# A change to a kernel

A Trainium2 kernel in raw Bass. Each change is traced through the code before it is run; then its result is given, and at the end why.

## The inputs

From the reference program:

~~~python
D_MODEL = 2048
BATCH = 1
SEQ = 256
DEPTH = 1
ATT_HEAD_DIM = 128
ATT_HEADS_PER_GROUP = 8
DILATION_GROUPS = ((128, 1), (512, 4), (2048, 16))
N_ATT_GROUPS = len(DILATION_GROUPS)
ATT_GROUP_WIDTH = ATT_HEADS_PER_GROUP * ATT_HEAD_DIM
ROPE_DIM = ATT_HEAD_DIM // 4
ROPE_THETA = 500000.0
ATT_BLOCK = 128
RET_HEADS = 8
RET_QK_DIM = D_MODEL // 16
RET_V_DIM = 2 * RET_QK_DIM
RET_CHUNK = 128
RET_ROT_BASE = 10000.0
N_EXPERT_GROUPS = 4
EXPERTS_PER_GROUP = 8
N_EXPERTS = N_EXPERT_GROUPS * EXPERTS_PER_GROUP
TOP_K = 2
EXPERT_HIDDEN = D_MODEL // 4
MOE_BLOCK = 128
ALPHA = (2.0 * DEPTH) ** 0.25
BETA = (8.0 * DEPTH) ** -0.25
LN_EPS = 1e-5
NEG_INF = -1e30
IN_SPLITS = (N_ATT_GROUPS * ATT_GROUP_WIDTH,) * 3 + (RET_HEADS * RET_QK_DIM,) * 2 + (RET_HEADS * RET_V_DIM,) * 2 + (D_MODEL,) * 2
IN_WIDTH = sum(IN_SPLITS)
kernel_name = "hybrid_dilated_attn_retention_hmoe_deepnorm"
_drawn_inputs = setup_inputs
def setup_inputs(seed: int = 0) -> dict:
    key = jax.random.key(seed)
    ks = jax.random.split(key, 17)
    f32 = jnp.float32
    L, D = DEPTH, D_MODEL
    nrm = lambda k, shape, scale: jax.random.normal(k, shape, f32) * scale
    return {
        "x": nrm(ks[0], (BATCH, SEQ, D), 1.0),
        "positions": jnp.broadcast_to(jnp.arange(SEQ, dtype=jnp.int32), (BATCH, SEQ)),
        "w_in": nrm(ks[1], (L, D, IN_WIDTH), D ** -0.5),
        "w_branch_attn": nrm(ks[2], (L, ATT_GROUP_WIDTH, D), ATT_GROUP_WIDTH ** -0.5),
        "w_branch_ret": nrm(ks[3], (L, RET_HEADS * RET_V_DIM, D), (RET_HEADS * RET_V_DIM) ** -0.5),
        "w_out": nrm(ks[4], (L, D, D), BETA * D ** -0.5),
        "ln1_scale": 1.0 + nrm(ks[5], (L, D), 0.02),
        "ln1_bias": nrm(ks[6], (L, D), 0.02),
        "w_group_router": nrm(ks[7], (L, D, N_EXPERT_GROUPS), D ** -0.5),
        "b_group_router": nrm(ks[8], (L, N_EXPERT_GROUPS), 0.01),
        "w_expert_router": nrm(ks[9], (L, N_EXPERT_GROUPS, D, EXPERTS_PER_GROUP), D ** -0.5),
        "b_expert_router": nrm(ks[10], (L, N_EXPERT_GROUPS, EXPERTS_PER_GROUP), 0.01),
        "w_expert_gate": nrm(ks[11], (L, N_EXPERTS, D, EXPERT_HIDDEN), D ** -0.5),
        "w_expert_up": nrm(ks[12], (L, N_EXPERTS, D, EXPERT_HIDDEN), D ** -0.5),
        "w_expert_down": nrm(ks[13], (L, N_EXPERTS, EXPERT_HIDDEN, D), BETA * EXPERT_HIDDEN ** -0.5),
        "ln2_scale": 1.0 + nrm(ks[14], (L, D), 0.02),
        "ln2_bias": nrm(ks[15], (L, D), 0.02),
    }
def setup_inputs(seed=0):
    import zlib
    import numpy as np
    out = dict(_drawn_inputs(seed))
    spreads = {}
    factors = {'b_group_router': 18.636, 'b_expert_router': 8.0, 'ln2_scale': 7.768, 'ln2_bias': 7.664}
    for name, (base, spread) in spreads.items():
        noise = np.random.default_rng([zlib.crc32(name.encode()), seed]).standard_normal(out[name].shape)
        drawn = base * np.exp(spread * noise) if base else spread * noise
        out[name] = __import__('jax').numpy.asarray(drawn.astype(out[name].dtype))
    for name, factor in factors.items():
        out[name] = (out[name] * factor).astype(out[name].dtype)
    return out
~~~

## The kernel

This version passes the check below. Parts that the changes do not touch are left out, as marked.

~~~python
import math
from contextlib import ExitStack
import numpy as np
import concourse.bass as bass
from concourse import mybir
F32 = mybir.dt.float32
F32R = mybir.dt.float32r
I32 = mybir.dt.int32
U32 = mybir.dt.uint32
ALU = mybir.AluOpType
ACT = mybir.ActivationFunctionType
AX_X = mybir.AxisListType.X
P = 128
SEQ = 256
TOK = SEQ // P
D = 2048
KD = D // P
CH = 512
DH = 128
# ... lines 20 to 22 left out
HH = HEADS // 2
# ... lines 24 to 28 left out
NE, NGRP, EPG = 32, 4, 8
HID = 512
KH = HID // P
ROWS = 32
QD = P // ROWS
QC = D // QD
ASSIGN = SEQ * 2
MORE = ASSIGN // ROWS
ALPHA = 2.0 ** 0.25
# ... lines 38 to 59 left out
RING = 4
# ... lines 61 to 79 left out
OUT = 4 * TPC
T2 = 2 * TILES
T3 = T2 + BR
T4 = T3 + OUT
# ... lines 84 to 97 left out
KQ = 8
# ... lines 99 to 101 left out
QS = KD // KQ
# ... lines 103 to 110 left out
    at = place(kind, k)
# ... lines 112 to 128 left out
CLASSES = 4
CM = SEQ // CLASSES
ROW_KEYS = SEQ + (NG - 1) * CM
KEYS = TOK * ROW_KEYS
# ... lines 133 to 137 left out
C_QS = C_TRI + P
C_KS = C_QS + 2 * TOK * HH
C_MASK = C_KS + 2 * TOK * HH
C_END = C_MASK + KEYS
R_IOTA = 0
# ... lines 143 to 145 left out
R_P = R_E + NE
R_ROW = R_P + 1
R_ID = R_ROW + 1
R_END = R_ID + P
def constants():
    t = np.arange(P)
    first = np.zeros((P, C_END), np.float32)
# ... lines 153 to 184 left out
def build(nc, x, positions, w_in, w_branch_attn, w_branch_ret, w_out, ln1_scale, ln1_bias,
# ... lines 186 to 189 left out
    def at(name, kb, shape, dtype=F32):
        return nc.alloc_sbuf_tensor_at(name, [P, *shape], dtype, offset=base + int(kb * KB) // 32 * 32)
# ... lines 192 to 200 left out
    QT = at("QT", 96, [NG, HH, SEQ])
    KTT = at("KTT", 108, [NG, HH, SEQ])
    VA = at("VA", 120, [TOK, CH])
    VC = at("VC", 124, [CLASSES, CH])
    QRT = at("QRT", 132, [HH, SEQ])
    KRT = at("KRT", 136, [HH, SEQ])
# ... lines 207 to 211 left out
    NAT = at("NAT", 180, [TOK, CH])
    TH = at("TH", 184, [TOK, CH])
    SM = at("SM", 188, [KEYS])
    PT = at("PT", 192.5, [KEYS])
# ... lines 216 to 218 left out
    ON = at("ON", 203.2, [TOK, DH])
# ... lines 220 to 226 left out
    RS = at("RS", 206.85, [TOK])
    EPS = at("EPS", 207.75, [TOK])
    BST = at("BST", 206.9, [TOK, 6])
    MV = at("MV", 206.95, [TOK, 2])
# ... lines 231 to 244 left out
    MT = at("MT", 164, [KD, SEQ])
    MH = at("MH", 0, [KD, SEQ], F32R)
    ML = at("ML", 16, [KD, SEQ], F32R)
    Z = at("Z", 180, [TOK, D])
# ... lines 249 to 252 left out
    ZN = Z
    ZACC = at("ZACC", 0, [TOK, D])
    WT0 = [at(f"WT0_{c}", kb, [8 * CH]) for c, kb in enumerate((0, 24))]
    RC = at("RC", 196, [R_END])
    WR = at("WR", 199.75, [KD, NGRP + NE])
    WST = at("WST", 188, [4, NGRP, 4 * EPG])
    WSG = at("WSG", 190, [4, 4 * NGRP])
    WRB = at("WRB", 190.25, [KD, NGRP + NE])
    LSN = at("LSN", 192.55, [2, KD])
    RCC = at("RCC", 192.7, [2, NGRP + NE])
    LSB = at("LSB", 202.05, [2, KD])
    BR_B = at("BR_B", 202.2, [NGRP + NE])
# ... lines 265 to 274 stand in the diff
    VE1 = at("VE1", 202.65, [TOK])
    RSTD1 = at("RSTD1", 202.7, [TOK])
# ... lines 277 to 300 left out
    LATER = at("LATER", 41, [2, TOK, NE])
    AC = small("AC", [TOK, NE])
    CUM = small("CUM", [TOK, NE])
# ... lines 304 to 317 left out
    XE = at("XE", 16, [2, KD, ROWS])
# ... lines 319 to 329 left out
    DIAG = at("DIAG", 40, [2, 2 * TOK, P])
# ... lines 331 to 354 left out
    TOKV = at("TOKV", 202, [TOK])
# ... lines 356 to 361 left out
    OB = at("OB", 112, [TOK, D])
    LNC = at("LNC", 128, [2, QC])
    LZ = at("LZ", 132, [QC])
    PS = ctx.enter_context(nc.psum_tensor("PS", [P, 8, CH], F32))
    S0, S1, S2, TB = 4, 5, 6, 7
    PL = 2 * P
    PST, PNS = 0, NE
    def sem(name):
        return ctx.enter_context(nc.semaphore(name))
    raw_landed = [sem(f"raw_landed{i}") for i in range(RAWS)]
    hi_done, lo_done, tile_used = sem("hi_done"), sem("lo_done"), sem("tile_used")
# ... lines 373 to 398 left out
    z_norm = sem("z_norm")
    placed, diag_ready, row_sums, row_read = sem("placed"), sem("diag_ready"), sem("row_sums"), sem("row_read")
    g_max, g_exp, v_diff, v_exp, assigned, counted, val_ready, row_done, table_ready = (
        sem("g_max"), sem("g_exp"), sem("v_diff"), sem("v_exp"), sem("assigned"), sem("counted"),
# ... lines 403 to 409 stand in the diff
    tanh_done, h_ready, h_turned, ht_ready = sem("tanh_done"), sem("h_ready"), sem("h_turned"), sem("ht_ready")
    y_act, y_dve, g_ready, spread, added = (sem("y_act"), sem("y_dve"), sem("g_ready"),
                                            sem("spread"), sem("added"))
    t_landed = [sem(f"t_landed{c}") for c in range(2)]
# ... lines 414 to 427 left out
    out_slots = out.rearrange("b s (q c) -> (b s q) c", c=QC)
# ... lines 429 to 440 left out
    def load_tile(eng, tile, src):
        if tile >= RAWS:
            eng.wait_ge(tile_used, tile - RAWS + 1 + RING)
        eng.dma_start(RAW[:, tile % RAWS], src).then_inc(raw_landed[tile % RAWS], 16)
    def split_high(act, tile, i):
        act.wait_ge(raw_landed[tile % RAWS], tile // RAWS * 16 + 16)
        act.wait_ge(tile_used, tile + 1)
        act.activation(WH[:, i % RING], RAW[:, tile % RAWS], ACT.Copy).then_inc(hi_done, 1)
# ... lines 449 to 452 left out
    def multiply_last(pe, tile, i, high, low, k0, bank):
        pe.wait_ge(lo_done, tile + RING + 1)
        for t in range(TOK):
            for j in range(KT):
                hs, ls = (s[:, k0 + j, t * P:(t + 1) * P] for s in (high, low))
                wh, wl = WH[:, i % RING, j], WL[:, tile % RAWS, j]
                pe.matmul(PS[:, bank + t], hs, wh, start=False, stop=False)
                pe.matmul(PS[:, bank + t], hs, wl, start=False, stop=False)
                mm = pe.matmul(PS[:, bank + t], ls, wh, start=False, stop=j == KT - 1)
            mm.then_inc((half_summed, tile_used)[t], 1)
    def multiply_tile(pe, tile, i, high, low, k0, bank, first, last):
        pe.wait_ge(lo_done, tile + RING + 1)
        for j in range(KT):
            for t in range(TOK):
                hs, ls = (s[:, k0 + j, t * P:(t + 1) * P] for s in (high, low))
                wh, wl = WH[:, i % RING, j], WL[:, tile % RAWS, j]
                end = last and j == KT - 1
                pe.matmul(PS[:, bank + t], hs, wh, start=first and j == 0, stop=False)
                pe.matmul(PS[:, bank + t], hs, wl, start=False, stop=False)
                mm = pe.matmul(PS[:, bank + t], ls, wh, start=False, stop=end)
        mm.then_inc(tile_used, 1)
        return mm
    GU_BANK, HT_BANK, Y_BANK, XE_BANK, SPREAD = 0, 1, 2, 3, 4
# ... lines 476 to 485 stand in the diff
    @block.sync
    def _(sp):
# ... lines 488 to 495 left out
        sp.sem_inc(lo_done, RING)
        sp.sem_inc(w_landed[place(2, 0) % PAIRS][0], 16)
# ... lines 498 to 522 left out
        def load_second(item, k):
            sp.wait_ge(gu_used, item * GU + 2)
            for c in range(2):
                load_block(1, k, item, c)
        def load_down(item, k):
            q = place(2, k) % PAIRS
            sp.wait_ge(gu_used, item * GU + 2 * GU)
            sp.dma_start(W[q][:].rearrange("p u n -> p (u n)"), whole_down[:, bass.ds(item, 1), :]
                         .rearrange("p e d -> p (e d)")).then_inc(w_landed[q][0], 16)
        def load_router(m):
            if m == 0:
                sp.wait_ge(tile_used, T2 + RING)
# ... lines 535 to 553 left out
        for n in range(BR):
# ... lines 555 to 558 left out
            if n in EARLY:
                if n == 30:
                    sp.wait_ge(y_read, 4)
                else:
                    sp.wait_ge(tile_used, T2 + RING)
                kind, e, c = EARLY[n]
                load_block(kind, e, e, c)
        def load_apart(c, j0, j1):
            cols = slice(j0 * HID, j1 * HID)
            sp.dma_start(WT0[c][:, cols], (gate_w, up_w)[c][:, 0, 1, cols]).then_inc(t_landed[c], 16)
        for n in range(OUT):
            j, i = divmod(n, TPC)
            load_tile(sp, T3 + n, w_o_k[:, KT * i:KT * i + KT, j * CH:(j + 1) * CH])
            if n == 27:
                load_apart(1, 4, 8)
            if n == 12:
                sp.wait_ge(m_low, KD)
# ... lines 576 to 579 left out
            if n == 11:
                sp.wait_ge(m_turned, 8)
                sp.dma_start(RC[:], route_consts).then_inc(rc_landed, 16)
            if n in LATE:
                if n == 12:
# ... lines 585 to 599 stand in the diff
        for v, row in ((ln1_scale, 0), (ln1_bias, KD)):
            sp.dma_start(LN1R[row:row + KD], v.rearrange("l (r n) -> (l r) n", n=P)).then_inc(s1_landed, 16)
        q = place(1, 1) % PAIRS
        for part in range(4):
            if part < 3:
                sp.wait_ge(gu_part, part + 1)
            else:
                sp.wait_ge(gu_used, GU + 2)
# ... lines 608 to 613 left out
        sp.wait_ge(gu_used, 2 * GU)
# ... lines 615 to 636 left out
        sp.wait_ge(gu_used, (NE - 1) * GU)
# ... lines 638 to 642 left out
        sp.wait_ge(gu_used, (NE - 1) * GU + 2)
        for c in range(2):
            load_last(0, NE - 1, c)
        sp.wait_ge(gu_used, NE * GU)
# ... lines 647 to 681 left out
    def _(pe):
        ident = CST[:, C_ID:C_ID + P]
        pe.sem_inc(gu_used, GU)
        pe.sem_inc(d_used, UNITS - GU)
        def keep_busy(bank, count, left, right):
            for _ in range(count):
                pe.matmul(PS[:, bank], left, right, start=True, stop=True)
# ... lines 689 to 691 left out
        def turn_x(b):
            if b == 0:
                pe.wait_ge(x_first, 16)
            elif b == 1 or b % 2 == 0:
# ... lines 696 to 698 left out
            for k in (2 * b, 2 * b + 1):
                for t in range(TOK):
                    c0 = (k % 2) * SEQ + t * P
                    mm = pe.transpose(PS[:, 2 + b % X_BANKS, c0:c0 + P], XN[:, t, k * P:(k + 1) * P], ident)
# ... lines 703 to 705 left out
        keep_busy(0, 1, SM[:, 0:P], SM[:, P:P + CH])
# ... lines 707 to 711 left out
        def att_scores(half, h):
            pe.wait_ge(turn_read, half * NT + turn_index("chunk", 2 * NG - 1, 1) + 2)
            if h:
# ... lines 715 to 720 stand in the diff
                        own = slice(u * P + c * CM, u * P + (c + 1) * CM)
                        mm = pe.matmul(PS[c * CM:(c + 1) * CM, S0 + u, c0:c0 + CM], QT[:, g, h, own], KTT[:, g, h, own],
                                       start=True, stop=True)
            mm.then_inc(scored, 1)
        def att_turn(half, h):
            pe.wait_ge(exped, half * HH + h + 1)
            for n in range(KEYS // P):
                u, col = divmod(n, ROW_KEYS // P)
                mm = pe.transpose(PS[:, S0 + u, col * P:(col + 1) * P], SM[:, n * P:(n + 1) * P], ident)
            mm.then_inc(p_turned, 1)
        def att_values(half, h):
            pe.wait_ge(pt_act, half * HH + h + 1)
            pe.wait_ge(pt_dve, half * HH + h + 1)
            chunk_read(half, 3 * NG - 1)
            pe.wait_ge(v_moved, 16 * V_MOVES * (half + 1))
# ... lines 736 to 746 stand in the diff
            pe.wait_ge(turn_read, half * NT + turn_index("chunk", 3 * NG + 1, 1) + 2)
            if h == 0:
                pe.wait_ge(o_norm, half * HH + HH)
            else:
                pe.wait_ge(r_masked, half * HH + h)
            pe.matmul(PS[:, S0, 0:SEQ], KRT[:, h, 0:P], QRT[:, h, :], start=True, stop=True)
            pe.matmul(PS[:, S0, SEQ:SEQ + P], KRT[:, h, P:SEQ], QRT[:, h, P:SEQ], start=True,
                      stop=True).then_inc(r_scored, 1)
        def ret_values(half, h):
# ... lines 756 to 759 left out
            for t in range(TOK):
                for k in range(t + 1):
                    c0 = t * P if k == 0 else SEQ
                    mm = pe.matmul(PS[:, S1, t * RV:(t + 1) * RV], ST[:, c0:c0 + P],
# ... lines 764 to 775 left out
        def turn(half, n, kind, a, t):
            bank = turn_bank(kind, a, t)
            pe.wait_ge(turn_read, half * NT + n + (0 if bank == S0 else 1))
# ... lines 779 to 846 left out
        rid = RC[:, R_ID:R_ID + P]
# ... lines 848 to 866 left out
        for n in range(OUT):
# ... lines 868 to 896 left out
            if n == CC_AT:
                pe.wait_ge(zt_read, TOK)
                pe.matmul(PS[:, 6, 0:2 * NR], RC[:, R_ONE:R_ONE + P], RCC[:].rearrange("p m n -> p (m n)"),
# ... lines 900 to 902 left out
        upper, ones = RC[:, R_U:R_U + P], RC[:, R_ONE:R_ONE + P]
# ... lines 904 to 908 left out
        keep_busy(2, FILL, rid, RC[:, R_IOTA:R_IOTA + CH])
        pe.wait_ge(members, 1)
        pe.matmul(PS[:, 6, 0:2 * TOK], upper, AC[:, :, 0:2], start=True, stop=False)
        pe.matmul(PS[:, 6, 2:2 * TOK], ones, AC[:, 0, 0:2], start=False, stop=True).then_inc(ranked, 1)
# ... lines 913 to 918 left out
        def count_rows():
            pe.matmul(PS[:, 7, PST:PST + NE], ones, CUM[:, 0], start=True, stop=True)
            pe.matmul(PS[:, 7, PNS:PNS + NE], ones, AC[:, 0], start=True, stop=False)
# ... lines 922 to 955 stand in the diff
                    pe.wait_ge(w_landed[pair_q][m], 16 * ALL_LOADS[pair_q][m])
                elif m == 0:
# ... lines 958 to 970 stand in the diff
                    if isinstance(item, int) and item == 1 and q == 1 and m == 0:
                        w, at_j = (W11, j) if j < 2 else (w, j - 2)
                    mm = pe.matmul(PS[c0:c0 + ROWS, gu_bank(item)], rows[:, k, 0:ROWS],
                                   w[:, at_j * HID:(at_j + 1) * HID], start=k < 2, stop=k >= KD - 2)
                if last and q == 1 and j == 3:
# ... lines 976 to 988 stand in the diff
            for b in range(KH):
                mm = pe.transpose(PS[:, HT_BANK, b * ROWS:(b + 1) * ROWS],
                                  HB[0:ROWS].rearrange("p (c b) -> p b c", b=KH)[:, b],
                                  RC[0:ROWS, R_ID:R_ID + ROWS])
            mm.then_inc(h_turned, 1)
        def turn_hidden_more(item):
            pe.wait_ge(h_ready, item + 1)
            for b in range(KH):
                mm = pe.matmul(PS[:, HT_BANK, b * ROWS:(b + 1) * ROWS],
                               HB[0:ROWS].rearrange("p (c b) -> p b c", b=KH)[:, b],
                               RC[0:ROWS, R_ID:R_ID + ROWS], start=True, stop=True)
            mm.then_inc(h_turned, 1)
        def down(item, k4, blocks, first=False, halves=False, more=False):
            pair_q = MORE_PAIRS[2] if more else LAST_PLACES[2, item] if halves else place(2, k4) % PAIRS
            for b in blocks:
                if b == 0:
                    pe.wait_ge(ht_ready, item + 1)
                    if not first:
# ... lines 1007 to 1013 left out
                elif b == 0:
                    pe.wait_ge(w_landed[pair_q][0], item * 12 + (16 * loads_until(2, k4, (0, 1, 2)) - 12 * k4))
# ... lines 1016 to 1048 left out
        def gather_sums():
            pe.wait_ge(xe_stored, NE * QS)
# ... lines 1051 to 1066 left out
        def spread_rows(item, t, gs=GS, by_pairs=False):
# ... lines 1068 to 1072 left out
            for part, y in ((0, YH), (1, YL)):
                if t == 0 and part == 1:
                    pe.wait_ge(y_dve, item + 1)
                for m in range(QD):
                    if by_pairs and part == 0 and m % 2 == 0:
                        pe.wait_ge(added, item * 4 + 2 * t + 1 + m // 2)
                    rows = slice(m * ROWS, (m + 1) * ROWS)
# ... lines 1080 to 1083 left out
        def take(item):
            return XE[:, item % 2]
# ... lines 1086 to 1112 left out
        def spread_compact(v):
# ... lines 1114 to 1116 left out
                pe.wait_ge(ln2_low, 1)
                pe.wait_ge(y_dve, NE - 1)
            each = ROW1[LN2_AT].rearrange("p j c -> p (j c)")[:, 0:QD * P:QD]
# ... lines 1120 to 1133 stand in the diff
        pe.wait_ge(diag_ready, 1)
        for f in range(2):
            pe.matmul(PS[:, 6 + f], ones, DIAG[:, f].rearrange("p a n -> p (a n)"), start=True,
                      stop=True).then_inc(row_sums, 1)
        turn_rows(2)
        down(0, 0, range(KH), first=True)
        pe.wait_ge(h_ready, 2)
        gate_up(2, 2, 0, take(0))
        turn_hidden(1)
        gather(3)
        gate_up(2, 2, 1, take(0))
        turn_rows(3)
# ... lines 1146 to 1149 left out
        pe.matmul(PS[0:1, 6, 0:MORE], VAL[:, 0:1], rid[:, 0:MORE], start=True, stop=True)
        pe.matmul(PS[0:1, 6, MORE:MORE + 1], VAL[:, 1:2], rid[:, 0:1], start=True,
# ... lines 1152 to 1174 left out
        for i in range(NE - 7, NE - 4):
            ahead(i, i % PAIRS)
            pe.wait_ge(h_ready, i + 3)
            gate_up(i + 3, (i + 3) % PAIRS, 0, take((i + 1) % 2))
            turn_hidden(i + 2)
        spread_rows(NE - 4, 0)
        gather(NE - 1)
        gate_up(NE - 2, 2, 1, take(0))
        turn_rows(NE - 1)
# ... lines 1184 to 1190 left out
        spread_rows(NE - 3, 1, GS29, by_pairs=True)
        down(NE - 2, 2, (2, 3), halves=True)
        pe.wait_ge(xe_stored, NE * QS)
# ... lines 1194 to 1205 stand in the diff
        pe.wait_ge(lnc_ready, 2)
        keep_busy(Y_BANK, LAST_FILL, rid, ZACC[:, 0, 0:CH])
        turn_hidden(NE - 1)
# ... lines 1209 to 1211 left out
        with pe.If(n_more > 0):
# ... lines 1213 to 1217 left out
            with pe.Fori(0, MORE) as i:
                with pe.If(i < n_more):
                    pe.wait_ge(y_dve, i + NE)
                    gather(i + NE)
                    turn_rows(i + NE)
                    for q in range(QS):
                        gate_up(i + NE, 0, q, take(0), more=True)
                    turn_hidden_more(i + NE)
                    down(i + NE, 0, range(KH), more=True)
# ... lines 1227 to 1232 left out
    def _(act):
        act.sem_inc(tile_used, RING)
        act.sem_inc(sums_read, 1)
        act.sem_inc(turn_read, 1)
        def high_x(b):
            act.wait_ge(x_turned, b + 1)
            act.activation(XH[:, 2 * b:2 * b + 2].rearrange("p k n -> p (k n)"), PS[:, 2 + b % X_BANKS],
                           ACT.Copy).then_inc(x_high, 1)
        def read_chunk(half, c):
            kind, g, _, _ = CHUNKS[c]
            act.wait_ge(tile_used, half * TILES + TPC * (c + 1) + RING)
            src = PS[:, pair(half, c):pair(half, c) + 2]
            if c in NATS:
# ... lines 1246 to 1252 left out
                if kind in ("qr", "kr"):
                    c0 = (C_QS if kind == "qr" else C_KS) + half * TOK * HH
                    for t in range(TOK):
                        for h in range(HH):
                            at_s = c0 + t * HH + h
                            last = act.activation(NAT[:, t, h * DH:(h + 1) * DH], PS[:, pair(half, c) + t, h * DH:(h + 1) * DH],
                                                  ACT.Copy, scale=CST[:, at_s:at_s + 1])
                    last.then_inc(nat_ready, 1)
                else:
                    act.activation(NAT[:], src, ACT.Copy).then_inc(nat_ready, 1)
            elif kind == "va" and g == 0:
                act.activation(VA[:], src, ACT.Copy).then_inc(sums_read, 1)
            elif kind == "va":
                act.wait_ge(r_norm, half * HH)
                act.activation(VS[:, g - 1], src, ACT.Copy).then_inc(sums_read, 1)
            elif kind == "vr":
                act.activation(VR[:, g], src, ACT.Copy).then_inc(sums_read, 1)
            else:
                dst = GT[:, half:half + 1, g // 2, :, (g % 2) * CH:(g % 2 + 1) * CH]
                act.activation(dst.rearrange("p o t n -> p (o t) n"), src, ACT.Tanh,
                               scale=0.5).then_inc(sums_read, 1)
        def read_turn(half, n, kind, a, t):
# ... lines 1275 to 1278 left out
            else:
                kd, g, _, _ = CHUNKS[a]
                buf = {"qa": QT[:, g], "ka": KTT[:, g], "qr": QRT, "kr": KRT}[kd]
# ... lines 1282 to 1287 left out
            act.activation(dst, src, ACT.Copy).then_inc(turn_read, 1)
# ... lines 1289 to 1294 left out
        def att_pt(half, h):
            act.wait_ge(p_turned, half * HH + h + 1)
            act.activation(PT[:, ROW_KEYS:KEYS], PS[:, S1, 0:ROW_KEYS], ACT.Copy).then_inc(pt_act, 1)
        def ret_read(half, h):
            act.wait_ge(r_turned, half * HH + h + 1)
            act.activation(RT[:, half * 2 * HH + 2 * h:half * 2 * HH + 2 * h + 2].rearrange("p f n -> p (f n)"), PS[:, S2],
                           ACT.Copy).then_inc(r_read, 1)
        def branch_high(q):
            for k in (2 * q, 2 * q + 1):
                high, src = (OH[:, k], OT[:, k]) if k < HEADS else (RH[:, k - HEADS], RT[:, k - HEADS])
                act.activation(high, src, ACT.Copy).then_inc(b_high, 1)
# ... lines 1306 to 1334 left out
        def read_merged(j, t):
            act.wait_ge(m_turned, TOK * j + t + 1)
            act.activation(MT[:, 4 * j:4 * j + 4, t * P:(t + 1) * P],
                           PS[:, S0 + t].rearrange("p (b n) -> p b n", b=4),
                           ACT.Copy, scale=0.5).then_inc(m_read, 1)
        def merged_high(q):
            for k in (2 * q, 2 * q + 1):
                act.activation(MH[:, k], MT[:, k], ACT.Copy).then_inc(m_high, 1)
# ... lines 1343 to 1353 left out
        act.wait_ge(tile_used, T3 - NA + RING)
        act.wait_ge(m_read, 3 * TOK)
        merged_high(M_PAIRS[-1])
        for n in range(OUT):
# ... lines 1358 to 1364 left out
            if n in Z_COPY:
# ... lines 1366 to 1368 left out
                for t in range(TOK):
                    act.activation(ZTJ[t][:], PS[:, 6 + t], ACT.Copy).then_inc(zt_read, 1)
        act.wait_ge(zt_turned, 3 * TOK + 1)
        act.activation(ZT3[:, 0], PS[:, 6], ACT.Copy).then_inc(zt_read, 1)
        act.wait_ge(z_half, 1)
        act.activation(ZT3[:, 1, 0:2 * P], PS[:, 7, 0:2 * P], ACT.Copy).then_inc(zt_half, 1)
        act.wait_ge(zt_turned, 3 * TOK + 2)
        act.activation(ZT3[:, 1, 2 * P:4 * P], PS[:, 3, 2 * P:4 * P], ACT.Copy).then_inc(zt_read, 1)
        act.wait_ge(nmr_ready, 1)
        for t in range(TOK):
            act.activation(ZN[:, t], Z[:, t], ACT.Identity, bias=NMR[:, t:t + 1],
                           scale=RSTD1[:, t:t + 1]).then_inc(z_norm, 1)
# ... lines 1381 to 1384 left out
        def odd_copy(item):
            act.wait_ge(gu_used, item * GU + 2 * GU + (2 if isinstance(item, int) and item == 0 else 0))
            act.activation(GB[0:ROWS], PS[2 * ROWS:3 * ROWS, gu_bank(item)], ACT.Copy)
            act.activation(UB[0:ROWS], PS[3 * ROWS:4 * ROWS, gu_bank(item)], ACT.Copy).then_inc(odd_copied, 1)
        def hidden_tanh(item):
            act.wait_ge(h_summed, item + 1)
# ... lines 1391 to 1407 stand in the diff
            act.wait_ge(h_turned, item + 1)
            act.activation(HT[:].rearrange("p b n -> p (b n)"), PS[:, HT_BANK, 0:KH * ROWS],
                           ACT.Copy).then_inc(ht_ready, 1)
        def y_high(item, w=WROW):
            act.wait_ge(d_used, (item + 2) * (UNITS - GU))
            act.wait_ge(w_ready, item + 1)
            if not isinstance(item, int) or item:
                act.wait_ge(spread, item * 4)
            act.activation(YH[:], PS[:, Y_BANK], ACT.Copy, scale=w[:, 0:1]).then_inc(y_act, 1)
        def ahead(item, buf):
            hidden_copy(item)
            rows_copy(item + 2)
            odd_copy(item + 1)
# ... lines 1421 to 1430 stand in the diff
        with act.Fori(0, NE // 2 - 2) as i:
            ahead(2 * i + 1, 1)
            ahead(2 * i + 2, 0)
        act.wait_ge(s2_landed, 32)
        act.activation(LN2H[LN2_AT], LN2[LN2_AT], ACT.Copy).then_inc(ln2_high, 1)
        hidden_copy(NE - 3)
        rows_copy(NE - 1)
        odd_copy(NE - 2)
        hidden_tanh(NE - 2)
        rows_scaled(NE - 1, 1)
# ... lines 1441 to 1443 left out
        for v in range(2):
            act.wait_ge(lnc_spread, v + 1)
            act.activation(LNC[:, v], PS[:, Y_BANK], ACT.Copy).then_inc(lnc_ready, 1)
        act.wait_ge(gu_used, (NE + 1) * GU)
        act.activation(GB[0:ROWS], PS[2 * ROWS:3 * ROWS, GU_BANK], ACT.Copy).then_inc(gate_copied, 1)
        act.activation(UB[0:ROWS], PS[3 * ROWS:4 * ROWS, GU_BANK], ACT.Copy).then_inc(odd_copied, 1)
        act.wait_ge(tanh_ready, 1)
        act.activation(TG[0:ROWS], GSUM_H[0:ROWS], ACT.Tanh, scale=0.5).then_inc(tanh_done, 1)
# ... lines 1452 to 1464 left out
    def _(dve):
# ... lines 1466 to 1509 left out
        def rotate(half, c, step):
# ... lines 1511 to 1515 left out
            def rows(tab, a, b):
# ... lines 1517 to 1533 left out
        def att_mask(half, h):
# ... lines 1535 to 1537 left out
            for u in range(TOK):
                cols = slice(u * ROW_KEYS, (u + 1) * ROW_KEYS)
                dve.tensor_tensor_reduce(SM[:, cols], PS[:, S0 + u, 0:ROW_KEYS],
# ... lines 1541 to 1544 left out
        def att_pt(half, h):
            dve.wait_ge(p_turned, half * HH + h + 1)
            dve.tensor_copy(PT[:, 0:ROW_KEYS], PS[:, S0, 0:ROW_KEYS]).then_inc(pt_dve, 1)
            dve.reciprocal(RS[:], SUM[:])
# ... lines 1549 to 1555 stand in the diff
            tri = CST[:, C_TRI:C_TRI + P]
            dve.tensor_tensor(ST[:, 0:P], PS[:, S0, 0:P], tri, ALU.mult)
            dve.tensor_copy(ST[:, P:SEQ], PS[:, S0, P:SEQ])
            dve.tensor_tensor(ST[:, SEQ:SEQ + P], PS[:, S0, SEQ:SEQ + P], tri, ALU.mult).then_inc(r_masked, 1)
        def ret_norm(half, h):
# ... lines 1561 to 1564 left out
            for t in range(TOK):
                last = dve.bn_aggr(MV[:, t], BST[:, t])
            last.then_inc(r_stats, 1)
# ... lines 1568 to 1610 left out
        def gate_a(j):
            dve.wait_ge(tile_used, T2 + A_END[j] + 1 + RING)
            g = GT[:, j // 2, 0, :, (j % 2) * CH:(j % 2 + 1) * CH]
            dve.scalar_tensor_tensor(TH[:], g, 1.0, PS[:, 0:2], ALU.add, ALU.mult).then_inc(y_read, 1)
        def gate_b(j):
            dve.wait_ge(tile_used, T2 + R_END_AT[j] + 1 + RING)
# ... lines 1617 to 1658 left out
        def residual(j):
# ... lines 1660 to 1662 left out
            dve.wait_ge(tile_used, T3 + TPC * (j + 1) + RING)
# ... lines 1664 to 1689 left out
        for t in range(TOK):
            if t == 0:
                dve.wait_ge(half_summed, 1)
            else:
                dve.wait_ge(tile_used, T4 + RING)
# ... lines 1695 to 1746 left out
        dve.tensor_tensor(AC[:], A[:, 0], A[:, 1], ALU.add).then_inc(members, 1)
# ... lines 1748 to 1752 left out
        dve.drain()
        for t in range(TOK):
            last = dve.tensor_tensor(CUM[:, t], LATER[:, 0, 0], LATER[:, 0, 1], ALU.add)
# ... lines 1756 to 1766 stand in the diff
            for n in range(2):
                dve.tensor_tensor(PICK[:, n], src, A[:, n], ALU.mult)
            dve.drain()
# ... lines 1770 to 1772 left out
        places = PS[:, 1, PL:PL + TOK * NE].rearrange("p (t e) -> p t e", t=TOK)
        def select(at):
            for t in range(TOK):
                dve.tensor_scalar(SELF[:, t], RC[:, R_IOTA:R_IOTA + ROWS], at[:, 0, t:t + 1], None, ALU.is_equal)
            dve.drain()
            for t in range(TOK):
                dve.scalar_tensor_tensor(SEL[:, t], RC[:, R_IOTA:R_IOTA + ROWS], at[:, 1, t:t + 1],
                                         SELF[:, t], ALU.is_equal, ALU.add).then_inc(sel_ready, 1)
        def select_next(item):
            dve.drain()
            dve.wait_ge(gathered, item)
            dve.tensor_scalar(YD[:], YD[:], -float(ROWS), None, ALU.add)
            dve.drain()
            select(YD)
        dve.wait_ge(placed, 1)
        dve.wait_ge(counted, 1)
        dve.tensor_copy(START[:], PS[:, 7, PST:PST + NE])
# ... lines 1790 to 1806 left out
        dve.tensor_tensor(RANK[:], places, over_tiles(START), ALU.subtract)
# ... lines 1808 to 1841 left out
        for f, v in enumerate((YPOS, WT)):
            for n in range(2):
                for t in range(TOK):
                    last = dve.tensor_scalar(DIAG[:, f, TOK * n + t], ident, v[:, n, t:t + 1], None, ALU.mult)
        last.then_inc(diag_ready, 1)
# ... lines 1847 to 1880 left out
        def row_weights(item, wrow=WROW):
# ... lines 1882 to 1890 left out
        def row_tokens(item, gs=GS):
            dve.drain()
            dve.tensor_tensor(gs[:], HIT[:, 0], HIT[:, 1], ALU.add).then_inc(g_ready, 1)
        def y_low(item, w=WROW):
# ... lines 1895 to 1897 left out
        def add_rows(item, t):
            for n in range(2):
                dve.wait_ge(spread, item * 4 + (2 * t + n + 1))
                z = ZACC[:, t, n * 2 * QC:(n + 1) * 2 * QC].rearrange("p (m c) -> p m c", m=2)
                dve.tensor_tensor(z, PS[:, SPREAD + 2 * n:SPREAD + 2 * n + 2], z, ALU.add).then_inc(added, 1)
        def row_stats():
# ... lines 1904 to 1908 left out
            for t in range(TOK):
                last = dve.bn_aggr(MV2[:, t], BS2[:, t].rearrange("p j s -> p (j s)"))
            last.then_inc(d_stats, 1)
# ... lines 1912 to 1918 left out
        def scale_rows(j, run):
# ... lines 1920 to 1922 left out
            for t in range(TOK):
                last = dve.scalar_tensor_tensor(OB[:, t, cols], OB[:, t, cols], RSTD2[:, t:t + 1],
                                                PS[:, norm_bank(j) + 1], ALU.mult, ALU.add)
            last.then_inc(normed, 1)
# ... lines 1927 to 1929 left out
        def norm_base(j):
# ... lines 1931 to 1935 left out
            for t in range(TOK):
                last = dve.scalar_tensor_tensor(ZACC[:, t, cols], PS[:, norm_bank(j) + 1], ALPHA, ZACC[:, t, cols],
                                                ALU.mult, ALU.add)
            last.then_inc(based, 1)
# ... lines 1940 to 1942 left out
        for f, rows in enumerate((YPR, WTR)):
            dve.wait_ge(row_sums, f + 1)
            dve.tensor_copy(rows[:], PS[:, 6 + f]).then_inc(row_read, 1)
# ... lines 1946 to 1956 left out
        dve.sem_inc(added, 2)
# ... lines 1958 to 1982 left out
        for t in range(TOK):
            last = dve.tensor_scalar(TOKV[:, t:t + 1], RC[:, R_P:R_P + 1], float(QD),
                                     float(QD * (t * P - SEQ * QD)), ALU.mult, ALU.add)
        last.then_inc(slots_ready, 1)
# ... lines 1987 to 2026 left out
        with dve.If(n_more > 0):
# ... lines 2028 to 2030 left out
            dve.sem_inc(again, 1)
# ... lines 2032 to 2044 left out
            dve.sem_inc(z_more, 1)
# ... lines 2046 to 2050 left out
    def _(pool):
# ... lines 2052 to 2058 left out
        def move_values(half, g):
# ... lines 2060 to 2063 left out
            for t in range(TOK):
                rows = slice((g - 1) * CM + t * part, (g - 1) * CM + (t + 1) * part)
                pool.dma_start(VC[rows].rearrange("m r c -> m (r c)"), VS[:, g - 1, t]).then_inc(v_moved, 16)
# ... lines 2067 to 2089 left out
def kernel(**inputs):
# ... lines 2091 to 2096 left out
    first, route = constants()
# ... lines 2098 to 2105 left out
~~~

## The check

Each version is built for the chip and then run in the instruction-level simulator with its race detector on. The run must end, and the outputs must be finite and agree with the reference within bounds. A version can fail by a data race, a semaphore race, a deadlock, NaN or inf, wrong values, a read of memory that it has not written, or a refusal by the build. The simulator fills memory that was never written with NaN and refuses most reads of bytes that still belong to an earlier tile.

## Change 1, to the kernel above

~~~diff
--- before.py
+++ after.py
@@ -265,10 +265,8 @@
     SEL = at("SEL", 200.5, [TOK, ROWS])
     SELF = at("SELF", 201, [TOK, ROWS])
     XG = at("XG", 44, [QC])
-    XG0 = at("XG0", 176, [QC])
-    XG1 = at("XG1", 178, [QC])
     W11 = at("W11", 44, [2 * HID])
-    SEL1 = at("SEL1", 201.25, [TOK, ROWS])
+    SEL01 = at("SEL01", 200.5, [TOK, 2, ROWS])
     OVER = at("OVER", 43, [NE, SEQ // ROWS - 1])
     BS1 = at("BS1", 202.4, [TOK, 4, 6])
     MV1 = at("MV1", 202.6, [TOK, 2])
@@ -403,7 +401,7 @@
         sem("val_ready"), sem("row_done"), sem("table_ready"))
     sel_ready, gathered, xg_stored, xe_turned, xe_stored = (sem("sel_ready"), sem("gathered"), sem("xg_stored"),
                                                             sem("xe_turned"), sem("xe_stored"))
-    members, ranked, xe_first = sem("members"), sem("ranked"), sem("xe_first")
+    members, ranked, xe_first, first_turned = sem("members"), sem("ranked"), sem("xe_first"), sem("first_turned")
     w_landed = [[sem(f"w_landed{q}_{c}") for c in range(2)] for q in range(PAIRS)]
     gu_used, d_used, w_ready = sem("gu_used"), sem("d_used"), sem("w_ready")
     odd_copied, h_summed = sem("odd_copied"), sem("h_summed")
@@ -476,10 +474,8 @@
     SLOT_AT, JOIN_AT = KH * ROWS, KH * ROWS + P
     def gu_bank(item):
         return 6 if isinstance(item, int) and item == 0 else GU_BANK
-    def xe_bank(item):
-        return SPREAD + 1 if isinstance(item, int) and item == 1 else XE_BANK
-    def xg(item):
-        return (XG0, XG1)[item] if isinstance(item, int) and item < 2 else XG
+    def first_place(k):
+        return (XE_BANK, SPREAD + 1)[k % 2], k // 2 * 2 * ROWS
     def norm_bank(j):
         return SPREAD + 2 * (j % 2)
     block = ctx.enter_context(nc.Block())
@@ -585,15 +581,17 @@
                     sp.wait_ge(y_read, 8)
                 kind, e, c = LATE[n]
                 load_block(kind, e, e, c)
+        sp.wait_ge(tile_used, T4 - 6 + RING)
+        load_apart(0, 0, 2)
         sp.wait_ge(tile_used, T4 - 4 + RING)
-        load_apart(0, 0, 4)
+        load_apart(0, 2, 4)
         sp.dma_start(W11[:], gate_w[:, 1, 1, 0:2 * HID]).then_inc(part_landed, 16)
-        sp.wait_ge(tile_used, T4 - 1 + RING)
-        load_apart(0, 4, 7)
-        load_apart(1, 0, 3)
+        sp.wait_ge(tile_used, T4 - 2 + RING)
+        load_apart(0, 4, 6)
+        load_apart(1, 0, 2)
         sp.wait_ge(tile_used, T4 + RING)
-        load_apart(0, 7, 8)
-        load_apart(1, 3, 4)
+        load_apart(0, 6, 8)
+        load_apart(1, 2, 4)
         for c in range(2):
             load_block(0, 2, 2, c)
         sp.wait_ge(lg_sums, 4 * TOK)
@@ -715,6 +713,7 @@
                 pe.wait_ge(o_norm, half * HH + h)
             for u in range(TOK):
                 pe.matmul(PS[:, S0 + u, 0:SEQ], QT[:, 0, h, u * P:(u + 1) * P], KTT[:, 0, h], start=True, stop=True)
+            for u in range(TOK):
                 for g in range(1, NG):
                     c0 = SEQ + (g - 1) * CM
                     for c in range(P // CM):
@@ -736,11 +735,12 @@
             for u in range(TOK):
                 for k in range(TOK):
                     blk = ROW_KEYS // P * u + k
-                    pe.matmul(PS[:, S0, u * P:(u + 1) * P], PT[:, blk * P:(blk + 1) * P],
+                    pe.matmul(PS[:, S0 + u, 0:P], PT[:, blk * P:(blk + 1) * P],
                               VA[:, k, h * DH:(h + 1) * DH], start=k == 0, stop=False)
+            for u in range(TOK):
                 for c in range(P // CM):
                     c0 = (ROW_KEYS // P * u + TOK) * P + c * CM
-                    mm = pe.matmul(PS[c * CM:(c + 1) * CM, S0, u * P:(u + 1) * P], PT[:, c0:c0 + CM],
+                    mm = pe.matmul(PS[c * CM:(c + 1) * CM, S0 + u, 0:P], PT[:, c0:c0 + CM],
                                    VC[:, P // CM * u + c, h * DH:(h + 1) * DH], start=False, stop=True)
             mm.then_inc(o_done, 1)
         def ret_scores(half, h):
@@ -922,34 +922,39 @@
             pe.matmul(PS[:, 7, PNS:PNS + NE], ones, AC[:, 1], start=False, stop=True).then_inc(counted, 1)
         def gather(item):
             pe.wait_ge(sel_ready, item * TOK + TOK)
-            if isinstance(item, int) and item < 2:
-                pe.wait_ge(z_norm, TOK)
-            else:
-                pe.wait_ge(xe_stored, item * QS)
-            sel, bank = (SEL1 if isinstance(item, int) and item == 1 else SEL), xe_bank(item)
+            pe.wait_ge(xe_stored, item * QS)
             for t in range(TOK):
                 channels = ZN[:, t].rearrange("p (j c h k) -> p j h c k", j=QS, h=QD // QS, k=KQ * QS // QD)
                 for m in range(QD):
-                    mm = pe.matmul(PS[m * ROWS:(m + 1) * ROWS, bank].rearrange("p (c k) -> p c k", c=P),
-                                   sel[:, t], channels[:, m // 2, m % 2], start=t == 0, stop=t == TOK - 1)
+                    mm = pe.matmul(PS[m * ROWS:(m + 1) * ROWS, XE_BANK].rearrange("p (c k) -> p c k", c=P),
+                                   SEL[:, t], channels[:, m // 2, m % 2], start=t == 0, stop=t == TOK - 1)
             mm.then_inc(gathered, 1)
+        def gather_turned(k):
+            bank, c0 = first_place(k)
+            a = k // KQ * KQ * P + k % KQ
+            for t in range(TOK):
+                mm = pe.matmul(PS[:, bank, c0:c0 + 2 * ROWS], ZN[:, t, a:a + KQ * P - k % KQ:KQ],
+                               SEL01[:, t].rearrange("p i r -> p (i r)"), start=t == 0, stop=t == TOK - 1)
+            mm.then_inc(first_turned, 1)
+            if k == KD - 1:
+                pe.sem_inc(gathered, 2)
         def turn_rows(item):
-            pe.wait_ge(xg_stored, item + 1)
+            pe.wait_ge(xg_stored, item - 1)
             for k in range(KD // QD):
-                mm = pe.transpose(PS[:, xe_bank(item), k * P:(k + 1) * P],
-                                  xg(item)[:].rearrange("p (c k) -> p k c", c=P)[:, k], rid)
+                mm = pe.transpose(PS[:, XE_BANK, k * P:(k + 1) * P],
+                                  XG[:].rearrange("p (c k) -> p k c", c=P)[:, k], rid)
             mm.then_inc(xe_turned, 1)
-        def gate_up(item, k4, q, rows, more=False, gathered_between=None, last=False):
-            by_place = isinstance(item, int) and item < 2 and q == 0
+        def gate_up(item, k4, q, rows, more=False, last=False, places=range(KQ)):
+            by_place = isinstance(item, int) and item < 2
             if not by_place:
                 pe.wait_ge(xe_stored, item * QS + (q + 1))
             pair_q = MORE_PAIRS[q] if more else LAST_PLACES[q, item] if last else place(q, k4) % PAIRS
             apart = isinstance(item, int) and item == 0 and q == 1
             if isinstance(item, int) and item == 1 and q == 1:
                 pe.wait_ge(part_landed, 16 * 6)
-            for m in range(2):
+            for m in range(2) if places[0] == 0 else ():
                 if apart:
-                    pe.wait_ge(t_landed[m], 16 * 3)
+                    pe.wait_ge(t_landed[m], 16 * (4, 3)[m])
                 elif more:
                     pe.wait_ge(w_landed[pair_q][m], item * 16 + 16 * (ALL_LOADS[pair_q][m] + 1 - NE))
                 elif last:
@@ -958,13 +963,13 @@
                     pe.wait_ge(w_landed[pair_q][0], item * 12 + (16 * loads_until(q, k4, (0, 1, 2)) - 12 * k4))
                 else:
                     pe.wait_ge(w_landed[pair_q][1], item * 8 + (16 * loads_until(q, k4, (0, 1)) - 8 * k4))
-            for j in range(KQ):
+            for j in places:
                 k = KQ * q + j
                 odd = j % 2
-                if by_place and j < KQ - 1:
-                    pe.wait_ge(xe_first, item * (KQ - 1) + j + 1)
+                if by_place and k < KD - 1:
+                    pe.wait_ge(xe_first, k + 1)
                 elif by_place:
-                    pe.wait_ge(xe_stored, item * QS + 1)
+                    pe.wait_ge(xe_stored, 2 * QS)
                 for m in range(2):
                     c0 = (2 * odd + m) * ROWS
                     w, at_j = WT0[m] if apart else W[pair_q][:, m], j
@@ -976,13 +981,10 @@
                     spread_norm2(2)
                     for m in range(2):
                         pe.wait_ge(late_landed[m], 16)
-                if gathered_between is not None and j % 2 and j < KQ - 1:
+                if isinstance(item, int) and item == 0 and q == 0 and odd and j < KQ - 1:
                     mm.then_inc(gu_part, 1)
-                    if j == 3:
-                        gather(gathered_between)
-                    elif j == 5:
-                        turn_rows(gathered_between)
-            mm.then_inc(gu_used, 2)
+            if places[-1] == KQ - 1:
+                mm.then_inc(gu_used, 2)
         def turn_hidden(item):
             if isinstance(item, int):
                 pe.wait_ge(h_ready, item + 1)
@@ -1120,14 +1122,20 @@
             pe.matmul(PS[:, Y_BANK], each, LN2H[LN2_AT, v], start=True, stop=False, tile_position=(ROWS, 0))
             pe.matmul(PS[:, Y_BANK], each, LN2L[LN2_AT, v], start=False, stop=True,
                       tile_position=(ROWS, 0)).then_inc(lnc_spread, 1)
-        gather(0)
+        pe.wait_ge(sel_ready, 2 * TOK)
+        pe.wait_ge(z_norm, TOK)
+        gather_turned(0)
+        gather_turned(1)
         place_rows()
-        turn_rows(0)
-        count_rows()
-        pe.wait_ge(sel_ready, 2 * TOK)
-        gate_up(0, 0, 0, take(0), gathered_between=1)
-        gate_up(1, 1, 0, take(1))
-        gate_up(0, 0, 1, take(0))
+        for k in range(KD):
+            q, j = divmod(k, KQ)
+            gate_up(0, 0, q, take(0), places=range(j, j + 1))
+            if k == 1:
+                count_rows()
+            if k + 2 < KD:
+                gather_turned(k + 2)
+            if q == 0:
+                gate_up(1, 1, 0, take(1), places=range(j, j + 1))
         gather(2)
         gate_up(1, 1, 1, take(1))
         turn_hidden(0)
@@ -1194,12 +1202,14 @@
         keep_busy(XE_BANK, 1, rid, Z[:, 0, 0:CH])
         for t in range(TOK):
             spread_rows(NE - 2, t, GS30, by_pairs=True)
+            if t == 0:
+                keep_busy(XE_BANK, 2, rid, Z[:, 0, 0:CH])
         number_slots()
         spread_compact(0)
         spread_norm2(0)
+        gate_up(NE - 1, 3, 0, take(1), last=True)
         spread_norm2(1)
         spread_compact(1)
-        gate_up(NE - 1, 3, 0, take(1), last=True)
         gather_sums()
         gate_up(NE - 1, 3, 1, take(1), last=True)
         spread_norm2(3)
@@ -1391,17 +1401,14 @@
             act.activation(TG[0:ROWS], GSUM_H[0:ROWS], ACT.Tanh, scale=0.5).then_inc(tanh_done, 1)
         def rows_copy(item):
             act.wait_ge(gathered, item + 1)
-            act.activation(xg(item)[:], PS[:, xe_bank(item)], ACT.Copy).then_inc(xg_stored, 1)
+            act.activation(XG[:], PS[:, XE_BANK], ACT.Copy).then_inc(xg_stored, 1)
         def rows_scaled(item, buf):
-            first = isinstance(item, int) and item < 2
-            act.wait_ge(xe_turned, item + 1)
+            act.wait_ge(xe_turned, item - 1)
             for j in range(QS):
                 for k in range(KQ):
-                    if first and j == 0 and k:
-                        last.then_inc(xe_first, 1)
                     at_k = KQ * j + k
                     c0 = at_k % 4 * P + at_k // 4 * ROWS
-                    last = act.activation(XE[:, buf, at_k], PS[:, xe_bank(item), c0:c0 + ROWS], ACT.Identity,
+                    last = act.activation(XE[:, buf, at_k], PS[:, XE_BANK, c0:c0 + ROWS], ACT.Identity,
                                           bias=LSB[:, 1, at_k:at_k + 1], scale=LSB[:, 0, at_k:at_k + 1])
                 last.then_inc(xe_stored, 1)
         def hidden_copy(item):
@@ -1421,10 +1428,12 @@
             hidden_tanh(item + 1)
             rows_scaled(item + 2, buf)
             y_high(item)
-        rows_copy(0)
-        rows_scaled(0, 0)
-        rows_copy(1)
-        rows_scaled(1, 1)
+        for k in range(KD):
+            act.wait_ge(first_turned, k + 1)
+            bank, c0 = first_place(k)
+            act.activation(XE[:, :, k], PS[:, bank, c0:c0 + 2 * ROWS].rearrange("p (i r) -> p i r", i=2), ACT.Identity,
+                           bias=LSB[:, 1, k:k + 1], scale=LSB[:, 0, k:k + 1]).then_inc(
+                *((xe_first, 1) if k < KD - 1 else (xe_stored, 2 * QS)))
         odd_copy(0)
         hidden_tanh(0)
         ahead(0, 0)
@@ -1549,7 +1558,7 @@
         def att_norm(half, h):
             dve.wait_ge(o_done, half * HH + h + 1)
             for t in range(TOK):
-                last = dve.tensor_scalar(ON[:, t], PS[:, S0, t * P:(t + 1) * P], RS[:, t:t + 1], None, ALU.mult)
+                last = dve.tensor_scalar(ON[:, t], PS[:, S0 + t, 0:P], RS[:, t:t + 1], None, ALU.mult)
             last.then_inc(o_norm, 1)
         def ret_mask(half, h):
             dve.wait_ge(r_scored, half * HH + h + 1)
@@ -1756,11 +1765,11 @@
         last.then_inc(assigned, 1)
         dve.wait_ge(ranked, 1)
         for t in range(TOK):
-            dve.scalar_tensor_tensor(SEL[:, t], RC[:, R_IOTA:R_IOTA + ROWS], PS[:, 6, 2 * t:2 * t + 1],
+            dve.scalar_tensor_tensor(SEL01[:, t, 0], RC[:, R_IOTA:R_IOTA + ROWS], PS[:, 6, 2 * t:2 * t + 1],
                                      AC[:, t, 0:1].broadcast_to((P, ROWS)), ALU.is_equal,
                                      ALU.mult).then_inc(sel_ready, 1)
         for t in range(TOK):
-            dve.scalar_tensor_tensor(SEL1[:, t], RC[:, R_IOTA:R_IOTA + ROWS], PS[:, 6, 2 * t + 1:2 * t + 2],
+            dve.scalar_tensor_tensor(SEL01[:, t, 1], RC[:, R_IOTA:R_IOTA + ROWS], PS[:, 6, 2 * t + 1:2 * t + 2],
                                      AC[:, t, 1:2].broadcast_to((P, ROWS)), ALU.is_equal,
                                      ALU.mult).then_inc(sel_ready, 1)
         def pick(dst, src):
~~~

### Trace

1. Hunks in order.
 - Buffers: `XG0`, `XG1`, `SEL1` go; `SEL01` ([2, 2, 32] at 200.5) arrives over `SEL`.
 - Semaphore `first_turned` is added.
 - `xe_bank`/`xg` become `first_place(k)`: bank 3 or 5, column `k // 2 * 64`.
 - Sync: the `load_apart` pieces and their `tile_used` waits are recut.
 - `att_scores` splits its u loop; `att_values`/`att_norm` move the u output to bank `S0 + u`.
 - PE: `gather_turned`, offsets in `turn_rows`, `gate_up(places=...)`.
 - PE start: items 0 and 1 run place by place. PE tail: two more `keep_busy` matmuls, and `gate_up(NE - 1, 3, 0)` moves earlier.
 - ACT: one 16-step loop replaces copy and scale for items 0 and 1.
 - DVE: writes `SEL01` in place of `SEL`/`SEL1`.

2. `SEL01` space. It takes 2·2·32·4 = 512 bytes, 200.5 to 201; `SELF` begins at 201. `SELF` is not hit, but `SEL` (256 bytes at 200.5) lies inside it. The DVE's later `select` therefore overwrites bytes that `gather_turned` reads, which step 9 examines.

3. Weight pieces. Does `load_apart` overwrite live `MH`/`ML`? `MH` is 16 rows of 1 KiB from 0, `ML` from 16. The index `n == 27` and `OUT = 4 * TPC` fit KT = 2, TPC = 8.
 - After `T4 - 6`, tile n = 25 (i = 1) is done, so k 0 to 3 are free: piece (0, 0, 2) is bytes 0 to 4 KiB.
 - `T4 - 4` frees k < 8: (0, 2, 4) is 4 to 8 KiB.
 - `T4 - 2` frees k < 12: (0, 4, 6) is 8 to 12 KiB, and (1, 0, 2) at 24 to 28 KiB is `ML` k 8 to 11.
 - `T4` frees the rest.
 Landed counts: c = 0 has four pieces, c = 1 has (4, 8), (0, 2), (2, 4), three. `16 * (4, 3)[m]` matches and waits for each total. Closed.

4. Attention banks. u = 0 goes to bank 4, u = 1 to bank 5. Could ACT still be reading bank 5 for `PT`? `pe.wait_ge(pt_act, ...)` and `pt_dve` stand first. Per bank, k = 0 starts, k = 1 and the two 64-row pieces accumulate, so no second `start` falls inside an open group. `att_norm` reads `S0 + t`, and the next `att_scores` waits `o_norm`; `ret_scores` at h = 0 waits all of `o_norm`. `turn_bank` is left out; no printed turn writes bank 5 between these.

5. `gather_turned` values. For k = 0, a = 0, columns 0, 8, ..., 1016: 128. For k = 9, a = 1025 and the end is 2048: 128. For k = 15, a = 1031, end 2048: 128. The output is partition c, channel `k // 8 * 1024 + 8c + k % 8`. The replaced route put `j*1024 + 8c + 4h + kk` at `at_k = 8j + 4h + kk`, the same channel. Columns end at 7·64 + 64 = 512, one bank. `SEL01[:, t]` flattens (i r); ACT unflattens the same way into `XE[:, :, k]`. Values close.

6. PSUM order there. gather_turned(2) writes bank 3 while place 0 was read from bank 3: is that ordered? `gate_up` at k = 0 waits `xe_first >= 1`, which ACT's read of place 0 raises, and only then comes `gather_turned(2)`. The middle trip k = 7 waits 8 before `gather_turned(9)` in bank 5. At k = 13 it waits 14 before `gather_turned(15)`. ACT may then be reading the other bank only. Each `start` clears bits of finished groups alone. Closed. Bank 6 held the ranks that DVE reads; `pe.wait_ge(sel_ready, 2 * TOK)` precedes item 0's use.

7. Counts. `xe_first` reaches 15; k = 14 waits 15; k = 15 waits `xe_stored >= 4`, raised by 4 at once. Item 2: `gather` waits 4, `turn_rows` waits `xg_stored >= 1`, `rows_scaled` waits `xe_turned >= 1`; all agree. `gu_used` gains arrive as item 0 q0, item 1 q0, item 0 q1, item 1 q1, as before. `gu_part` is raised at j = 1, 3, 5, matching Sync's three waits. The weight waits run at `places[0] == 0`. DVE's `counted` comes after k = 1, and k = 0 and 1 need only ACT and loads. No cycle.

8. `XG` shares 44 with `W11`. Its first write is now `rows_copy(2)` in `ahead(0, 0)`, after `hidden_copy(0)` waits `h_turned`, and `turn_hidden(0)` follows `gate_up(1, 1, 1)`, the reader of `W11`. Ordered.

9. The release of `SEL01`. `gather_turned(15)` is issued in trip k = 13. Its final matmul carries `mm.then_inc(first_turned, 1)`; then a separate `pe.sem_inc(gathered, 2)` follows. The replaced code raised `gathered` on the matmul itself. Who waits? `select_next(2)`: `dve.wait_ge(gathered, item)` with value 2, then `select(YD)` writes `SELF`, drains, and writes `SEL[:, t]`, bytes 200.5 to 200.75. Those are `SEL01[:, 0]`, the moving operand of the t = 0 matmuls of place 15. Does the standalone increment follow the completion of those reads? The Trainium skill's PSUM page puts semaphore ops among sequencer-only instructions: the sequencer waits for earlier instructions to be dispatched, not completed, so an increment after a matmul is not a completion signal; a drain or the matmul's own increment is. Neither is here.

10. Does something else order the write? DVE's last printed waits before `select_next(2)` are `placed` and `counted`, raised by `place_rows` before the loop and `count_rows` at k = 1; neither follows `gather_turned(15)`. ACT's `first_turned >= 16` does, but DVE does not wait on it in a printed line. The `diag_ready`/`row_sums` exchange comes after `gather(2)` on PE, which itself needs `sel_ready >= 6` from this very `select`, so it cannot order it. Lines 1946 to 1956 are left out and might hold one more wait; none printed does. The finding: a write of `SEL` with no completion edge from the last reads of `SEL01`. The kernel's many `dve.drain()` calls between dependent operations suggest that completion inside an engine is tracked.

11. Tail. `keep_busy(XE_BANK, 2, ...)` writes bank 3 after `pe.wait_ge(xe_stored, NE * QS)`, so ACT has finished that bank; `Z` stays live for later `gather(i + NE)`. The moved `gate_up(NE - 1, 3, 0)` needs `xe_stored` and last loads released by `gu_used (NE - 1) * GU + 2`, already reached before it. ACT's `lnc_spread` waits lie after the ACT work that feeds it. Closed on printed lines.

12. Weighing. Channel mapping, bank alternation, loads and counts close. The remaining fault is step 9: the bare `pe.sem_inc(gathered, 2)` lets DVE overwrite bytes that place 15's matmuls may still read. Timing would rarely spoil values, so a detector report is the likelier first failure. The doubt is how the simulator orders a bare increment after a matmul on the same queue. The forecast is a data race.

Verdict before the run: it fails with a data race (chance of passing: 42 in 100).

### Result

The version read memory that it had not written, or went out of bounds.

~~~text
RuntimeError: Attempt to read data for sbuf tensor SEL01_127 (id: 85) accessed memory that's potentially conflicting with
  - SEL_123 (line 191, 
~~~

## Trying a fix

Step 9 found this fault: `SEL01_127` is the operand still being read, `SEL_123` its overlapping successor; the message is cut after `line 191`. The repair must raise `gathered` on place 15's last matmul. Giving ACT that same signal keeps one increment per matmul.

~~~diff
--- before.py
+++ after.py
@@ -936,7 +936,5 @@
                 mm = pe.matmul(PS[:, bank, c0:c0 + 2 * ROWS], ZN[:, t, a:a + KQ * P - k % KQ:KQ],
                                SEL01[:, t].rearrange("p i r -> p (i r)"), start=t == 0, stop=t == TOK - 1)
-            mm.then_inc(first_turned, 1)
-            if k == KD - 1:
-                pe.sem_inc(gathered, 2)
+            mm.then_inc(*((first_turned, 1) if k < KD - 1 else (gathered, 2)))
         def turn_rows(item):
             pe.wait_ge(xg_stored, item - 1)
@@ -1430,5 +1428,5 @@
             y_high(item)
         for k in range(KD):
-            act.wait_ge(first_turned, k + 1)
+            act.wait_ge(*((first_turned, k + 1) if k < KD - 1 else (gathered, 2)))
             bank, c0 = first_place(k)
             act.activation(XE[:, :, k], PS[:, bank, c0:c0 + 2 * ROWS].rearrange("p (i r) -> p i r", i=2), ACT.Identity,
~~~

`gathered` now jumps from 0 to 2 only when place 15's last matmul completes, so a DVE wait for 1 or 2 orders `SEL` after every `SEL01` read. ACT waits for 15 `first_turned` counts, then `gathered >= 2`; item 2 still brings 3. The risks are a left-out `select` call that does not wait on `gathered`, and a second fault hidden in the moved tail. A pass is likelier than not. Chance of passing: 77 in 100.

The patched version passed the check.

The pass confirms that raising `gathered` on place 15's matmul orders `SEL`'s overwrite after the reads; it says nothing of a chip, where the patched version was not run. It cures the fault, adds no wait and gives up no part of the change. The line that calls `select` for item 2 is left out, so its wait on `gathered` is inferred from the printed `select_next` and from the pass. "The repair must raise `gathered` on place 15's last matmul" is too strong: a DVE wait for `first_turned` at 16 before `select(YD)` would order the same write.

## Why change 1 failed

The deciding rule is in the Trainium skill's PSUM page: a sequencer instruction waits only for earlier engine instructions to be dispatched, so its increment is no completion signal. Before the change `gather` raised `gathered` on its own last matmul, and item 1 read `SEL1`, which `select` does not write. A chip is exposed too: by the same page place 15 could multiply by a newly written selection (not run).

The trace in hindsight. Steps 9 and 10 reach the real cause. Step 12 is where the forecast fails. It took "a detector report" as the likelier outcome of an unordered write, and so chose a data race. Its "Timing would rarely spoil values" is not borne out either: a read of `SEL01` is refused over `SEL` only if `SEL` was written first, so in this run the overwrite did come before a read that still needed the old bytes.

Two things already set down point to the outcome that occurred. The bytes change hands between two names, as step 2 says: "`SEL` (256 bytes at 200.5) lies inside it". The check's own text says that the simulator refuses most reads of bytes that still belong to an earlier tile. Step 12 never asked which of the two reports the simulator would give.

Its "The doubt is how the simulator orders a bare increment" is answered in the direction that step 9 gave: the patched version passes once that increment sits on the matmul. Step 10 is false in where it looks for a left-out wait: lines 1946 to 1956 stand after DVE's wait for `row_sums`, which PE raises only after `gather(2)`, and `gather(2)` needs the `select` in question, so a wait in those lines would come too late. The failing run shows that no wait in other left-out lines protected the bytes either. Step 7 settled semaphore values but not what completion the `gathered` increment stands for; step 9 supplied that.

To carry over. When an engine instruction's own increment is replaced by a separate semaphore instruction on the same queue, check whether its waiter overwrites what the earlier instructions read, or touches what they write, with no drain or other completion signal between. If the overwritten bytes carry a second tensor name and the overwrite comes before the late read, the simulator may refuse that read in place of giving a race report.
